# A change to a kernel

A Trainium2 kernel in Tile. Each change is traced through the code before it is run; then its result is given, and at the end why.

## The inputs

From the reference program:

~~~python
D_MODEL = 1024
BATCH = 1
SEQ = 2048
DEPTH = 2
DEC_BATCH = 8
DEC_SEQ = 4
PAST_LEN = 4096
PAGE_SIZE = 128
N_MIXERS = 2
N_ATTN_LAYERS = (DEPTH + N_MIXERS - 1) // N_MIXERS
N_RWKV_LAYERS = DEPTH // N_MIXERS
N_META = 16
RMS_EPS = 1e-6
A_HEADS = 16
A_KV_HEADS = 4
A_GROUP = A_HEADS // A_KV_HEADS
A_HEAD_DIM = 64
A_WIDTH = A_HEADS * A_HEAD_DIM
A_KV_WIDTH = A_KV_HEADS * A_HEAD_DIM
WINDOW = 128
BLOCK = 128
N_BUCKETS = 32
MAX_DISTANCE = 128
R_HEAD_DIM = 64
R_HEADS = D_MODEL // R_HEAD_DIM
R_WIDTH = R_HEADS * R_HEAD_DIM
DECAY_LORA = 64
ICLR_LORA = 64
GN_EPS = 64e-5
N_SHIFT_MIX = 6
kernel_name = "hybrid_swa_sink_rwkv7_step"
_drawn_inputs = setup_inputs
def setup_inputs(seed: int = 0) -> dict:
    key = jax.random.key(seed)
    ks = jax.random.split(key, 32)
    nrm = jax.random.normal
    f32 = jnp.float32
    NA, NR = N_ATTN_LAYERS, N_RWKV_LAYERS
    return {
        "x_prompt": nrm(ks[0], (BATCH, SEQ, D_MODEL), f32),
        "x_sample": nrm(ks[1], (DEC_BATCH, DEC_SEQ, D_MODEL), f32),
        "cache_win_k": nrm(ks[2], (NA, DEC_BATCH, min(WINDOW, PAST_LEN), A_KV_HEADS, A_HEAD_DIM), f32),
        "cache_win_v": nrm(ks[3], (NA, DEC_BATCH, min(WINDOW, PAST_LEN), A_KV_HEADS, A_HEAD_DIM), f32),
        "state_wkv": 0.3 * nrm(ks[4], (NR, DEC_BATCH, R_HEADS, R_HEAD_DIM, R_HEAD_DIM), f32),
        "state_shift": nrm(ks[5], (NR, DEC_BATCH, D_MODEL), f32),
        "meta_tokens": nrm(ks[6], (N_META, D_MODEL), f32),
        "rel_bias_table": 0.5 * nrm(ks[7], (N_BUCKETS, A_HEADS), f32),
        "norm_gain": 1.0 + 0.05 * nrm(ks[8], (DEPTH, D_MODEL), f32),
        "final_gain": 1.0 + 0.05 * nrm(ks[9], (D_MODEL,), f32),
        "attn_w_in": nrm(ks[10], (NA, D_MODEL, 2 * A_WIDTH + 2 * A_KV_WIDTH), f32) * D_MODEL ** -0.5,
        "attn_sinks": 0.5 * nrm(ks[11], (NA, A_HEADS), f32),
        "attn_w_out": nrm(ks[12], (NA, A_WIDTH, D_MODEL), f32) * A_WIDTH ** -0.5,
        "rwkv_mu": jax.random.uniform(ks[13], (NR, N_SHIFT_MIX, D_MODEL), f32),
        "rwkv_w_in": nrm(ks[14], (NR, 4, D_MODEL, R_WIDTH), f32) * D_MODEL ** -0.5,
        "rwkv_w0": -1.0 + 0.5 * nrm(ks[15], (NR, R_WIDTH), f32),
        "rwkv_w1": nrm(ks[16], (NR, D_MODEL, DECAY_LORA), f32) * D_MODEL ** -0.5,
        "rwkv_w2": 0.5 * nrm(ks[17], (NR, DECAY_LORA, R_WIDTH), f32) * DECAY_LORA ** -0.5,
        "rwkv_a0": 0.5 * nrm(ks[18], (NR, R_WIDTH), f32),
        "rwkv_a1": nrm(ks[19], (NR, D_MODEL, ICLR_LORA), f32) * D_MODEL ** -0.5,
        "rwkv_a2": 0.5 * nrm(ks[20], (NR, ICLR_LORA, R_WIDTH), f32) * ICLR_LORA ** -0.5,
        "rwkv_k_k": 0.85 + 0.05 * nrm(ks[21], (NR, R_WIDTH), f32),
        "rwkv_k_a": 1.0 + 0.05 * nrm(ks[22], (NR, R_WIDTH), f32),
        "rwkv_r_k": 0.1 * nrm(ks[23], (NR, R_HEADS, R_HEAD_DIM), f32),
        "rwkv_ln_gamma": 1.0 + 0.05 * nrm(ks[24], (NR, R_WIDTH), f32),
        "rwkv_ln_beta": 0.02 * nrm(ks[25], (NR, R_WIDTH), f32),
        "rwkv_w_out": nrm(ks[26], (NR, R_WIDTH, D_MODEL), f32) * R_WIDTH ** -0.5,
    }
def setup_inputs(seed=0):
    import zlib
    import numpy as np
    out = dict(_drawn_inputs(seed))
    spreads = {}
    factors = {'attn_sinks': 8.0, 'rwkv_k_k': 4.482, 'rwkv_ln_gamma': 2.707, 'rwkv_ln_beta': 6.633}
    for name, (base, spread) in spreads.items():
        noise = np.random.default_rng([zlib.crc32(name.encode()), seed]).standard_normal(out[name].shape)
        drawn = base * np.exp(spread * noise) if base else spread * noise
        out[name] = __import__('jax').numpy.asarray(drawn.astype(out[name].dtype))
    for name, factor in factors.items():
        out[name] = (out[name] * factor).astype(out[name].dtype)
    return out
~~~

## The kernel

This version passes the check below. Parts that the changes do not touch are left out, as marked.

~~~python
import math
from contextlib import ExitStack
import numpy as np
import concourse.bass as bass
import concourse.tile as tile
from concourse import mybir
from concourse._compat import with_exitstack
F32 = mybir.dt.float32
F16 = mybir.dt.float16
I32 = mybir.dt.int32
AF = mybir.ActivationFunctionType
ALU = mybir.AluOpType
AX = mybir.AxisListType
PSUM = bass.MemoryType.PSUM
DRAM = bass.MemoryType.DRAM
P = 128
D = 1024
KC = 8
NB = 8
# ... lines 20 to 24 left out
def tile_hybrid_step(ctx: ExitStack, tc: tile.TileContext, a, o, c):
    nc = tc.nc
    v_, s_, g_, t_ = nc.vector, nc.scalar, nc.gpsimd, nc.tensor
# ... lines 28 to 31 left out
    def act(out, in_, func=AF.Identity, **kw):
        return s_.activation(out=out, in_=in_, func=func, **kw).ins
    def tt(e, out, in0, in1, op):
        return e.tensor_tensor(out=out, in0=in0, in1=in1, op=op).ins
    def stt(out, in0, scalar, in1, op0, op1):
        v_.scalar_tensor_tensor(out=out, in0=in0, scalar=scalar, in1=in1, op0=op0, op1=op1)
    def dma(out, in_):
        return nc.sync.dma_start(out=out, in_=in_).ins
    cst = ctx.enter_context(tc.tile_pool(name="cst", bufs=1))
    dram = ctx.enter_context(tc.tile_pool(name="dram", bufs=1, space=DRAM))
    dramr = ctx.enter_context(tc.tile_pool(name="dramr", bufs=3, space=DRAM))
    HS = [(0, slice(0, 64)), (1, slice(64, 128))]
# ... lines 44 to 63 left out
    v_d = scratch("v", lambda t: [ntok(t), 2, 512])
# ... lines 65 to 69 left out
    bk_d = per_block("bk", lambda n: [P, KC, n // 32, 64])
    ar_d = per_block("ar", lambda n: [P, n // 32, KC, 64])
# ... lines 72 to 76 left out
    def rms_scale(pool, x, n, junk):
        ssq = pool.tile([P, 1], F32, name="ssq", bufs=2)
        if isinstance(junk, list):
            part = pool.tile([P, 2], F32, name="part", bufs=2)
# ... lines 81 to 144 left out
    def out_rows(kp, ch):
        cols = slice(ch * 512, ch * 512 + 512)
# ... lines 147 to 156 left out
        ch, kp = i // 4, i % 4
# ... lines 158 to 168 left out
    ws_r = wrx.enter_context(tc.tile_pool(name="wsr", bufs=1, side="right", reuse_waits="tile"))
# ... lines 170 to 184 left out
        for ch in range(2):
# ... lines 186 to 190 left out
    with ExitStack() as ph:
        smp = ph.enter_context(tc.tile_pool(name="smp", bufs=1))
        cs = ph.enter_context(tc.tile_pool(name="c0", bufs=1))
        big = ph.enter_context(tc.tile_pool(name="big0", bufs=2))
        wk = ph.enter_context(tc.tile_pool(name="wk0", bufs=1))
# ... lines 196 to 200 left out
        def load_x(b):
            res = []
            for t in blocks[b]:
                if b < 2:
                    room = wk.tile([P, 2, D], F32, name="room", tag=("gT", "qp")[b], bufs=2)
                    res.append((t, load_rows(big, t, room[:, 0]), room[:, 1]))
                else:
                    res.append((t, load_rows(big, t, big.tile([P, D], F32, name="x", tag="xr")), None))
# ... lines 209 to 234 left out
        def keys_values(b, x, prev=None):
# ... lines 236 to 244 left out
            for half in range(2):
# ... lines 246 to 249 left out
                to = slice(112 if b == 0 else P, kp.shape[-1])
# ... lines 251 to 254 left out
            vts = {}
            for t in blocks[b]:
                n, off = ntok(t), place[t][1]
                vt = wk.tile([P, 256], F32, name="vt", tag="vt", bufs=6)
# ... lines 259 to 264 left out
        def queries(b, x):
# ... lines 266 to 268 left out
            for gs in groups(nb):
# ... lines 270 to 272 left out
                sl = slice(gs[0], gs[-1] + 1)
# ... lines 274 to 280 left out
        def gates(b, x):
            nb = width[b]
            gT = wk.tile([P, KC, nb], F32, name="gT", tag="gT", bufs=2)
            for x_, gs in enumerate(groups(nb)):
# ... lines 285 to 287 left out
                sl = slice(gs[0], gs[-1] + 1)
# ... lines 289 to 327 left out
        w_g = [load_block(ws, big, ("big", "xr")[i % 2], pair_cols(1536, i), [KC, P], f"wg{i}", gain0, f"ws{12 + i}", late=i%2) for i in range(8)]
# ... lines 329 to 337 left out
        v_.tensor_scalar(out=sinks, in0=sinks, scalar1=8.0, scalar2=None, op0=ALU.mult)
# ... lines 339 to 347 left out
        def softmax(s, rows, nh, w, sk):
# ... lines 349 to 353 left out
            es = wk.tile([P, 16], F32, name="es", bufs=3)
# ... lines 355 to 501 left out
        for b in range(nblk):
            if b < 2:
                (kf, kp, vts), qp = front[b], qps[b]
            else:
                kf, kp, vts = keys_values(b, xb[b], kp)
# ... lines 507 to 521 left out
            if b + 1 == nblk:
                w_o = [reload(2, i, f"ws{i}") for i in range(8)]
# ... lines 524 to 564 left out
        v_.tensor_copy(out=kt_o.rearrange("p (i c) -> p i c", i=2), in_=ktm[:, 0:2, :])
# ... lines 566 to 570 left out
    wp = wpx.enter_context(tc.tile_pool(name="w1", bufs=1, reuse_waits="tile"))
    wc = wrx.enter_context(tc.tile_pool(name="wc", bufs=1, side="right", reuse_waits="tile"))
# ... lines 573 to 592 left out
    order = [min(1, nblk - 1), 0] + list(range(2, nblk))
# ... lines 594 to 596 left out
    def load_consts():
# ... lines 598 to 606 left out
        v_.tensor_scalar(out=k_k, in0=k_k, scalar1=-1.0, scalar2=None, op0=ALU.mult)
        k_a = vec("k_a", "rwkv_k_a")
        k_b = wp.tile([P, KC, 1], F32, name="k_b")
        v_.tensor_scalar(out=k_b, in0=k_a, scalar1=-0.5, scalar2=1.0, op0=ALU.mult, op1=ALU.add)
        k_h = wp.tile([P, KC, 1], F32, name="k_h")
        v_.tensor_scalar(out=k_h, in0=k_a, scalar1=0.5, scalar2=None, op0=ALU.mult)
        rk = wp.tile([P, KC, 1], F32, name="rk")
        dma(rk[:, :, 0], a["rwkv_r_k"][0].rearrange("(g e) d -> (e d) g", e=2))
        sels = wp.tile([P, 2, KC, 32], F32, name="sels")
# ... lines 616 to 624 left out
        l2t = wp.tile([P, 2, 2, 256], F16, name="l2t")
# ... lines 626 to 629 left out
    with ExitStack() as ph:
        big = ph.enter_context(tc.tile_pool(name="big1", bufs=4, reuse_waits="tile"))
        wk = ph.enter_context(tc.tile_pool(name="wk1", bufs=1, reuse_waits="tile"))
# ... lines 633 to 711 left out
        held = tc.issue_after(st_["load"])
# ... lines 713 to 748 left out
        for b in range(nblk):
# ... lines 750 to 753 left out
            if b == order[0]:
                with tc.issue_after(st_["load"]):
                    w2h, w2l, k_k, k_b, k_h, sel, rsel, fold, rst, rst0, l2s = load_consts()
                prs = [mix_pair(wk, x, xn, st_["dx"], width[b], rk_place(x)) for x in range(2)]
            for _ in range(-(-8 // nblk)):
                if loads:
                    loads.pop(0)()
    idle = lambda: iter(())
    PRE = min(3, len(units) - 1)
    nbuf = {"L": 6, "BK": 4, "Z": 4}
    class Unit:
        pass
    def begin(idx, t, off, n, kind):
        u = Unit()
        u.idx, u.t, u.off, u.n, u.kind = idx, t, off, n, kind
        u.nch = n // 32
        u.np = (u.nch + 1) // 2
        u.cols = slice(off, off + n)
# ... lines 772 to 777 stand in the diff
            room = wl.tile([P, 2, 2 * KC * 64], F32, name="rooml", tag="L", bufs=nbuf["L"])
            u.spare = room[:, 1, 512:768].rearrange("p (g v) -> p g v", v=64)
            u.BKs = room[:, 1, 0:512].rearrange("p (h g c x) -> p h g c x", h=2, g=4, c=1)
        for half in range(2):
            hs = slice(half * 4, half * 4 + 4)
            BK = es.tile([P, 4, 4, 64], F32, name="BK", tag="BK", bufs=nbuf["BK"]) if u.kind == "p" else u.BKs[:, half]
            dma(BK, bk_d[u.blk][:, hs, u.c0:u.c0 + u.nch, :])
            u.BK.append(BK)
        for c2 in range(u.np):
            if u.kind == "p":
                L = wl.tile([P, 2, 2, KC, 64], F32, name="L", tag="L", bufs=nbuf["L"])
            else:
                L = room[:, 0].rearrange("p (e c g x) -> p e c g x", e=2, c=1, g=KC)
            u.L.append(L)
            w, c0 = min(2, u.nch - 2 * c2), u.c0 + 2 * c2
            for e, ps_ in HS:
                dma(L[ps_, e].rearrange("p c g x -> p (c g x)"), ar_d[u.blk][ps_, c0:c0 + w].rearrange("p c g x -> p (c g x)"))
            yield 0.8
    us = [begin(i, *x) for i, x in enumerate(units[:-1])]
    for i, u in enumerate(us):
        u.next = us[i + 1] if i + 1 < len(us) else None
    sample = begin(len(us), *units[-1])
# ... lines 800 to 804 left out
    v_.tensor_copy(out=smk_a, in_=smk_s[:, 0:32])
# ... lines 806 to 810 left out
    def scores(u, c2):
        nch = u.nch
        mk = smk_s if u.kind == "s" else smk
        w = min(2, nch - 2 * c2)
        L = u.L[c2]
        pss = banks(u)
        for g in range(KC):
            for cc in range(w):
                for e, ps_ in HS:
                    u.scored = mm(pss[e][64 * cc:64 * cc + 64, g, :], u.BK[g // 4][ps_, g % 4, 2 * c2 + cc, :], L[ps_, e, cc, g, :], True, True)
        for cc in range(w):
            r0 = 64 * cc
            for e in range(2):
                la = u.LAs[32 * (1 - e):32 * (1 - e) + 32, :, 2 * c2 + cc]
                sc = pss[e][r0:r0 + 32, :, 0:32].rearrange("p (h g) i -> p h g i", h=2)
                if u.kind == "s":
                    for half in range(2):
                        tt(v_, la[:, half], sc[:, half], smk_a[r0:r0 + 32, None, :].broadcast_to([32, 4, 32]), ALU.mult)
                else:
                    act(la, sc)
        for cc in range(w):
            r0 = 64 * cc
            for e in range(2):
                tt(v_, L[OS[e], e, cc], pss[e][r0:r0 + 64], mk[r0:r0 + 64, None, :].broadcast_to([64, KC, 64]), ALU.mult)
    def inverse(u, room=None, ln=None):
        nch = u.nch
        nl = nch * 16
        la_d = dramr.tile([2, nl // 2, 32, 32], F32, name="la_d", tag=f"la_d{nch}")
        u.tt_d = tt_d = dramr.tile([32, 4, 4 * nch * 32], F32, name="tt_d", tag=f"tt_d{nch}")
# ... lines 840 to 842 left out
        eng = v_ if u.idx == 1 else g_
        if u.kind == "m":
            room = wl.tile([P, 2, 32 * 32], F32, name="roomm", tag="L", bufs=nbuf["L"])
        if room is not None:
            LA = room[:, 0].rearrange("p (j i) -> p j i", i=32)
            XX = room[:, 1].rearrange("p (a k i) -> p a k i", a=2, i=32)
        else:
            LA = wk.tile([P, 32, 32], F32, name="LA", tag="LA", bufs=2)
            XX = None
        if XX is None:
            X = wk.tile([P, 16, 32], F32, name="X", tag="X", bufs=2)
            XT = wk.tile([P, 16, 32], F32, name="XT", tag="XT")
        else:
            X, XT = XX[:, 0], XX[:, 1]
        if ln is None:
            ln = wp.tile([P, 32], F32, name="ln", tag=("mu", "rst0")[u.idx % 2])
        if nch < 4:
            g_.memset(LA, 0.0)
            g_.memset(ln, 1.0)
        for hh in range(2):
            dma(LA[hh * 64:hh * 64 + nl], la_d.rearrange("e l j i -> (e l) j i"))
            dma(ln[hh * 64:hh * 64 + nl], ln_d[u.idx].rearrange("q c g i -> (q c g) i"))
        tt(eng, LA, LA, ln.unsqueeze(2).broadcast_to([P, 32, 32]), ALU.mult)
        dma(X, c["laneid"])
        low = 16 if u.kind == "m" else 0
# ... lines 868 to 873 stand in the diff
                shape = [P, ks.stop - ks.start, w]
                if shape[1] <= 0:
                    continue
                tt(eng, XT[:, ks, :w], LA[:, j:j + 1, j + 1:j + 1 + w].broadcast_to(shape), X[:, ks, j:j + 1].broadcast_to(shape), ALU.mult)
                tt(eng, X[:, ks, j + 1:j + 1 + w], X[:, ks, j + 1:j + 1 + w], XT[:, ks, :w], ALU.add)
        for eng, k0, k1 in reversed(cut):
            u.inverted = tt(eng, X[:, k0:k1], X[:, k0:k1], ln[:, None, :].broadcast_to([P, k1 - k0, 32]), ALU.mult)
        for hh in range(2):
            dma(tt_d[hh:32:2].rearrange("k q (l i) -> (q l) k i", i=32), X[hh * 64:hh * 64 + nl])
    def fill(gen, budget):
        while budget > 0:
            x = next(gen, None)
            if x is None:
# ... lines 887 to 890 left out
    with ExitStack() as ph:
        wk = ph.enter_context(tc.tile_pool(name="wk2", bufs=1, reuse_waits="tile"))
# ... lines 893 to 921 left out
        def scaled(b, i0, ps, span, pes, sq, rkh):
            us, off, n, kind = span
            nch, c0 = n // 32, off // 32
            gs, cols = slice(i0, i0 + 2), slice(off, off + n)
# ... lines 926 to 1016 left out
        for x, b in enumerate(order):
# ... lines 1018 to 1028 left out
            for i0 in range(0, 8, 2):
# ... lines 1030 to 1044 left out
                sq = wk.tile([P, 2, nb], F32, name="sq", tag="sq", bufs=1)
# ... lines 1046 to 1048 left out
                sums = [(i0, sq, rkh)]
                if b == order[0]:
                    for i in range(i0, i0 + 2):
                        cols = slice((i // 4) * 512, (i // 4) * 512 + 512)
                        w_vv.append(load_block(wv, ws, f"ws{2 + i % 2}", [(whole, rw[2][:, 2 * (i % 4):2 * (i % 4) + 2, cols])],
# ... lines 1054 to 1056 left out
            if follow is None:
                if delay:
                    todo.append((b, prv))
# ... lines 1060 to 1062 left out
                es = wrx.enter_context(tc.tile_pool(name="es", bufs=1, side="right", reuse_waits="tile"))
                wl = wrx.enter_context(tc.tile_pool(name="wl", bufs=1, side="right", reuse_waits="tile"))
                for u in us[:PRE]:
                    for _ in load_vectors(u):
                        pass
                if nblk > 2:
                    banks = lambda u: [pd.tile([P, KC, 64], F32, name="pz", tag="pd") for _ in range(2)]
                    las = wk.tile([P, 2048], F32, name="las", tag="dx", bufs=1)
                    room1 = wk.tile([P, 2, 1024], F32, name="room1", tag="xn", bufs=1)
                    for i, x0, room in ((1, 0, room1), (0, 1024, None)):
                        u = us[i]
# ... lines 1074 to 1080 stand in the diff
            if not (delay and follow is None):
                todo.append((b, prv))
            if not (delay and follow in (None, order[-1])):
                for tb, pv in todo:
                    for t in blocks[tb]:
                        for _ in values(t, pv):
                            pass
# ... lines 1088 to 1092 left out
                head_sums(hp, *y)
            norms(b, hp)
    with ExitStack() as ph:
        lt = ph.enter_context(tc.tile_pool(name="lt", bufs=1, reuse_waits="tile"))
        zs = ph.enter_context(tc.tile_pool(name="zs", bufs=1, reuse_waits="tile"))
        wk = ph.enter_context(tc.tile_pool(name="wk3", bufs=1, reuse_waits="tile"))
        cs = ph.enter_context(tc.tile_pool(name="c3", bufs=1, reuse_waits="tile"))
# ... lines 1100 to 1106 stand in the diff
            places = ((pr, "Y0"), (pr, "Y1")) if u.idx < PRE and early[0] % 2 else ((pz, "pz"), (pz, "pz"))
            return [place_.tile([P, KC, 64], F32, name="pz", tag=tag) for place_, tag in places]
        w_g, w_o = [], []
        def load_w(m, dst, key, part):
            for i in range(2 * part, 2 * part + 2):
                w = (ws_l if m == 0 else wv).tile([P, 2, 2, 512], F16, name=f"{key}{i}", tag=f"ws{(i + 4) % 8}" if m == 0 else f"wvv{i}")
                dma(w, wsp_d[m][i])
                dst.append(w)
        def late_consts():
            for dst, key in ((lng, "rwkv_ln_gamma"), (lnb, "rwkv_ln_beta")):
                gv = a[key].rearrange("o (g e d) -> o e g d", e=2, d=64)
                for e in range(2):
                    dma(dst[:, e], gv[:, e].broadcast_to([P, 8, 64]))
            dma(fg, a["final_gain"].rearrange("(o d) -> o d", o=1).broadcast_to([P, D]))
        LSs = []
        for i in range(4):
            st = wp.tile([P, 2, KC, 64], F32, name=f"LS_{i}", tag=f"xq{i}")
            for e, es_ in HS:
                act(st[es_, e], ident[es_, None, es_].broadcast_to([64, KC, 64]))
            LSs.append(st)
        Zs = [(zs if i > 1 else wp).tile([P, 2, KC, 64], F32, name=f"Z_{i}", tag=("w2h", "w2l", "Z_2", "Z_3")[i]) for i in range(nbuf["Z"])]
        for e in range(2):
            for i in range(nbuf["Z"]):
                g_.memset(Zs[i][OS[e].start:OS[e].start + 32, e], 0.0)
        lng = lt.tile([P, 2, 8, 64], F32, name="lng")
        lnb = lt.tile([P, 2, 8, 64], F32, name="lnb")
# ... lines 1133 to 1141 stand in the diff
                u.pe = room[:, 128:192].rearrange("p (g c) -> p g c", c=8)
            else:
                u.pe = wk.tile([P, KC, u.nch], F32, name="pe", tag="pe", bufs=4)
            dma(u.pe, pe_d[u.idx])
# ... lines 1146 to 1162 stand in the diff
        MARK = -1
        def new_Z(u, ch):
            Z = Zs[Zcount[0] % nbuf["Z"]]
            Zcount[0] += 1
            for e in range(2):
                load_v(u, ch, e, Z)
            return Z
        def load_v(u, ch, e, Z):
            b0, r0 = OS[e].start, u.off + ch * 32
            anchors["SP"] = dma(Z[b0 + 32:b0 + 64, e].rearrange("p g d -> p (g d)"), v_d[u.t][r0:r0 + 32, e, :])
        LScount = [0]
        over = []
        def keys(u, c2):
            w = min(2, u.nch - 2 * c2)
            if u.kind == "s":
                u.LS[c2] = [u.room[:, 1]]
            else:
                u.LS[c2] = [LSs[(LScount[0] + cc) % 4] for cc in range(w)]
                LScount[0] += 2
            for half in range(2):
                hs = slice(half * 4, half * 4 + 4)
                ps = pz.tile([P, 4, 2, 64], F32, name="kt", tag="pz")
                for j in range(4):
                    t_.transpose(out=ps[:w * 64, j].rearrange("p e d -> p (e d)"),
                                 in_=u.BK[half][:, j, 2 * c2:2 * c2 + w, :].rearrange("p c x -> p (c x)"), identity=ident)
                for cc in range(w):
                    for e in range(2):
                        act(u.LS[c2][cc][OS[e], e, hs, :], ps[cc * 64:cc * 64 + 64, :, e, :])
# ... lines 1191 to 1199 left out
        def released():
            st = ExitStack()
            for x in anchors.values():
                st.enter_context(tc.issue_after(x))
            return st
        def run(gen, budget=None, to=None):
            with released():
                while budget is None or budget > 0:
                    x = next(gen, None)
                    if x is None or (x == MARK and to == MARK):
                        return
                    if budget is not None and x != MARK:
                        budget -= x
        def chain(u, ch):
            Z, L, LS = u.Z[ch], u.L[ch // 2][:, :, ch % 2], u.LS[ch // 2][ch % 2]
            C = [pr.tile([P, 2, 4, 64], F32, name="C", tag=f"C{gh}", bufs=1) for gh in range(2)]
            R0s = wp.tile([P, 4, 64], F32, name="R0s", tag="l1_1")
            head = ExitStack()
            for i in range(4):
                for gh in (1, 0):
                    for e in (1, 0):
                        gr, q0 = gh * 4 + i, quad(e, gh)
                        m = mm(C[0][q0:q0 + 32, 0, i, :], L[:, e, gr, 0:32], Z[:, e, gr, :], True, True)
                        if (i, gh, e) == (0, 1, 1):
                            head.enter_context(tc.issue_after(m))
            head.close()
            anchors["PE"] = m
            anchors["ACT"] = act(R0s, C[0][:, 0])
            if ch + 1 < u.nch:
                Zn = new_Z(u, ch + 1)
                u.Z.append(Zn)
            elif u.next is not None:
                Zn = new_Z(u.next, 0)
                u.next.Z.append(Zn)
            else:
                Zn = None
            yield
            anchors["PE"], anchors["ACT"] = solve(u, ch, Z, R0s, C[1][:, 0])
            yield
            for gh in range(2):
                Sp = C[gh][:, 1]
                gs = slice(4 * gh, 4 * gh + 4)
                for gr in range(4 * gh, 4 * gh + 4):
                    for e, ps_ in HS:
                        anchors["PE"] = mm(Sp[ps_, gr % 4, :], LS[:, e, gr, :], Z[:, e, gr, :], True, True)
                if Zn is None:
                    if gh == 0:
                        u.S = wl.tile([P, KC, 64], F32, name="S", tag="L", bufs=nbuf["L"])
                    tt(v_, u.S[:, gs], Sp, u.pe[:, gs, ch:ch + 1].broadcast_to([P, 4, 64]), ALU.mult)
                else:
                    for e, ps_ in HS:
                        anchors["DVE"] = tt(v_, Zn[ps_, e, gs], Sp[ps_], u.pe[ps_, gs, ch:ch + 1].broadcast_to([64, 4, 64]), ALU.mult)
        def outputs(u, ch):
            if ch % 2 == 0:
                return
            if ch == 1:
                u.Y = []
            x = ch // 2
            Y = pr.tile([P, KC, 64], F32, name=f"Y{x}", tag=f"Y{x}", bufs=1)
            u.Y.append(Y)
            head = ExitStack()
            for gr in range(KC):
                for c_ in (ch, ch - 1):
                    for e in range(2):
                        q0 = 64 * e + 32 * (c_ % 2)
                        m = mm(Y[q0:q0 + 32, gr, :], u.L[x][:, e, c_ % 2, gr, 32:64], u.Z[c_][:, e, gr, :], True, True)
                        if (gr, c_, e) == (0, ch, 0):
                            head.enter_context(tc.issue_after(m))
            head.close()
        def sample_chain(u):
            sw = a["state_wkv"][0].rearrange("(bp b2) (g e) v k -> b2 v g bp e k", b2=2, e=2)
            so = o["new_wkv_s"][0].rearrange("(bp b2) (g e) v k -> b2 v g bp e k", b2=2, e=2)
            Z, L = u.Z[0], u.L[0][:, :, 0]
            ysum = wk.tile([32, 2, KC, 64], F32, name="ysum", tag="LAs", bufs=1)
            R0s = u.spare
            room = [es.tile([P, 2, NB * 64], F32, name=f"room{i}", tag="BK", bufs=nbuf["BK"]) for i in range(2)]
# ... lines 1276 to 1278 left out
            def old_state(gr, ps):
                sl = sls[gr % 2]
# ... lines 1281 to 1307 left out
            LS = u.LS[0][0]
            room = [wk.tile([P, 2, NB * 64], F32, name="room", tag="LA", bufs=2) for _ in range(2)]
# ... lines 1310 to 1329 left out
        def new_state(u, old_state, ums, outs, so, Z, LS):
# ... lines 1331 to 1336 left out
            for gr in range(KC):
                ST = old_state(gr, bank())
                um = ums[gr % 2]
                for e in range(2):
                    tt(v_, um[OS[e]], Z[OS[e], e, gr, None, :].broadcast_to([64, NB, 64]),
                       bmk[OS[e]].unsqueeze(2).broadcast_to([64, NB, 64]), ALU.mult)
                Sp = bank().rearrange("p a b -> p (a b)")
                for e, ps_ in HS:
                    mm(Sp[ps_], LS[OS[e], e, gr, :], um[OS[e]].rearrange("p b v -> p (b v)"), True, True)
                tt(v_, ST, ST, Sp.rearrange("p (b v) -> p b v", v=64), ALU.add)
                tt(v_, ST, ST, u.pe[:, gr, :].unsqueeze(2).broadcast_to([P, NB, 64]), ALU.mult)
# ... lines 1348 to 1350 left out
                sl = outs[gr % 2]
                act(sl.rearrange("p b e k -> p (b e k)"), ps.rearrange("p a b -> p (a b)"))
                for b2 in range(2):
                    for e in range(2):
                        g_.dma_start(out=so[b2, :, gr, :, e], in_=sl[b2 * 64:b2 * 64 + 64, :, e])
                if gr % 2 == 1:
                    yield 0.8
        def group_norm(u):
            n = u.n
            if u.kind == "s":
                u.ytm = u.Ys
            else:
                u.ytm = lt.tile([P, 2, 8, 64], F32, name="ytm", tag="ytm", bufs=1)
            y = u.ytm[:n].rearrange("p e g d -> p (e g) d")
# ... lines 1365 to 1402 stand in the diff
            yield from gate_dense(u, ch)
            yield MARK
            yield from gate_mul(u, ch)
        def gate_dense(u, ch, room=None):
            n = u.n
            if ch == 0:
                u.yp, u.gate_room = [], room
                bi, off = place[u.t]
                u.xg = wk.tile([P, KC // 2, 2, 2, n], F16, name="xg", tag="xg", bufs=1)
                dma(u.xg.rearrange("p q h u n -> p (q h u) n"),
                    xg_d[bi].rearrange("p q h u n -> p (q h u) n")[:, :, off + u.off:off + u.off + n])
# ... lines 1414 to 1420 stand in the diff
            n = u.n
            hs = slice(4 * ch, 4 * ch + 4)
            gt = u.gt if u.gate_room is None else u.gate_room[:, ch]
            g4 = gt[:n].rearrange("p (g e d) -> p g e d", e=2, d=64)
            tt(v_, g4, g4, u.ytm[:n, :, hs, :].rearrange("p e g d -> p g e d"), ALU.mult)
            yps = pf.tile([P, 4, n], F32, name="yps", tag="pd")
            for j in range(4):
                t_.transpose(out=yps[:, j, :], in_=gt[:n, j * P:(j + 1) * P], identity=ident[:n, :n])
            if u.kind == "p":
                yp = wk.tile([P, 2, 4, n], F16, name="yp", tag="yp", bufs=2)
            else:
                if ch == 0:
                    u.yps = wp.tile([P, 2, 2, 4, n], F16, name="yps", tag="rst")
                yp = u.yps[:, ch]
            act(yp[:, 0], yps, scale=1.0 / WSC)
            stt(yp[:, 1], yps, 1.0 / WSC, yp[:, 0], ALU.mult, ALU.subtract)
            u.yp.append(yp)
            yield 0.5
        def project_out(u, ch):
            n, t = u.n, u.t
            if ch == 0:
                u.h1 = lt.tile([P, D], F32, name="h1", tag="h1", bufs=1)
                u.ssq = wk.tile([P, 2], F32, name="ssq2", bufs=2)
                dma(u.h1[:n], h1_d[t] if t else h1_d[0][32:64])
            h1 = u.h1
            sl = slice(ch * 512, (ch + 1) * 512)
            ps = pf.tile([P, 512], F32, name="po", tag="pd")
            yield from dense_steps(ps[:n], lambda kc, part: w_o[ch * 4 + kc // 2][:, kc % 2, part, :],
# ... lines 1449 to 1462 stand in the diff
                else:
                    dma(o["y_prompt"][0, (t - 1) * P:t * P, :], h1)
        def sample_all():
            yield from elementwise(sample)
            sample.room = wl.tile([P, 2, 2, KC, 64], F32, name="rooms", tag="L", bufs=nbuf["L"])
            Z = sample.room[:, 0]
# ... lines 1469 to 1471 left out
            sample.Z.append(Z)
            yield from sample_chain(sample)
            yield from group_norm(sample)
        for i in (1, 0, 2)[:PRE]:
            gen2 = elementwise(us[i])
            for _ in range(1) if i == 2 else gen2:
                with tc.issue_after(us[1].inverted) if i == 2 else ExitStack():
                    next(gen2, None)
        anchors["PE"] = us[PRE - 1].scored
        Z0 = new_Z(us[0], 0)
        for e, ps_ in HS:
            g_.memset(Z0[ps_, e], 0.0)
        us[0].Z.append(Z0)
        for part in range(2):
            load_w(0, w_g, "wg", part)
        keys(us[0], 0)
        if len(us) > 1:
            keys(us[1], 0)
        front = sample_all()
        def both():
            yield from front
            yield from sample.update
# ... lines 1494 to 1507 stand in the diff
            if u.next is not None and (u is us[0] or ch == 3):
                keys(u.next, 1)
            if u.next is not None and ch == 2:
                keys(u.next, 0)
            next(ahead, None)
            if last:
                for _ in ahead:
                    pass
        for i, u in enumerate(us):
            pe, ew = [idle()] * 4, [idle()] * 4
# ... lines 1518 to 1528 stand in the diff
                if (i, ch) == (2, 0) or len(us) == 1:
                    late_consts()
                rec = chain(u, ch)
# ... lines 1532 to 1537 stand in the diff
                run(ew[ch], 1.8)
                run(pe[ch], VB.get((i, ch), (1.2, 1.9))[1])
                if i == 0 and PRE > 2:
                    with released(), tc.issue_after(us[1].inverted):
                        for _ in gen2:
                            pass
                next(rec, None)
                if ch == 1:
                    run(ew[ch])
                elif ch == 0:
                    run(ew[ch], 2.0)
                if i < 2:
                    run(pe[ch], VB.get((i, ch), (0, 0, 1.2))[2])
                else:
                    run(pe[ch], to=MARK)
                    rests.append(pe[ch])
                if u.next is None and ch == 3:
                    after_rhs()
                    room = es.tile([P, 2, 512], F32, name="gts", tag="BK", bufs=nbuf["BK"])
                    run(gate_dense(u, 0, room))
                    run(gate_dense(u, 1, room))
                if (i, ch) == (1, 1):
                    run(rest_v)
                for part in PLAN.get((i, ch), ()):
# ... lines 1562 to 1591 left out
        for _ in rest():
# ... lines 1593 to 1625 left out
    same = (jj[:, None] // 4 == t32[None, :] // 4).astype(f)
# ... lines 1627 to 1641 left out
    out["headsel"] = hs
    out["fold"] = (np.arange(P)[:, None] % 32 == np.arange(16)[None, :]).astype(f)
    return out
def _outs(seq):
    return [("y_prompt", (1, seq, D)), ("y_sample", (8, 4, D)), ("new_k_p", (1, 1, 128, 4, 64)),
            ("new_v_p", (1, 1, 128, 4, 64)), ("new_wkv_p", (1, 1, 16, 64, 64)), ("new_shift_p", (1, 1, D)),
            ("new_k_s", (1, 8, 128, 4, 64)), ("new_v_s", (1, 8, 128, 4, 64)), ("new_wkv_s", (1, 8, 16, 64, 64)),
# ... lines 1649 to 1655 stand in the diff
        arrays["in_" + name] = x
        a[name] = nc.dram_tensor("in_" + name, x.shape, mybir.dt.from_np(x.dtype), kind="ExternalInput").ap()
    for name, x in _consts().items():
        x = np.ascontiguousarray(x)
        arrays["c_" + name] = x
        c[name] = nc.dram_tensor("c_" + name, x.shape, mybir.dt.from_np(x.dtype), kind="ExternalInput").ap()
    outs = _outs(inputs["x_prompt"].shape[1])
    for name, shape in outs:
        o[name] = nc.dram_tensor("out_" + name, shape, F32, kind="ExternalOutput").ap()
    with tile.TileContext(nc, schedule_with_timeline_sim=True) as tc:
        tile_hybrid_step(tc, a, o, c)
    return nc, arrays, ["out_" + name for name, _ in outs]
# ... lines 1668 to 1672 left out
~~~

## The check

Each version is built for the chip and then run in the instruction-level simulator with its race detector on. The run must end, and the outputs must be finite and agree with the reference within bounds. A version can fail by a data race, a semaphore race, a deadlock, NaN or inf, wrong values, a read of memory that it has not written, or a refusal by the build. The simulator fills memory that was never written with NaN and refuses most reads of bytes that still belong to an earlier tile. Tile gives a tile its slot at its first write; tiles of one tag take their slots in the order in which the code first writes them, while other ready work may be reordered; a deadlock over slots is found when the kernel is built. The race detector takes semaphore waits and drains, with what follows from them, as order. Queue order serves between TensorE's matmuls and transposes, except in the row-tile case below; on another engine it does not order a compute instruction's write after an earlier compute instruction's read, whatever the distance. It also counts as data races, when nothing orders them, two engines on one PSUM bank and 32-partition quadrant, reads included; two matmuls from different row tiles of one tiling mode into one bank and quadrant; and two Pool instructions in which different Q7 cores both read or both write the same 16 partitions, the cores being counted from each operand's start partition. A wait on an engine's compute instruction covers its earlier compute instructions. Most reads of SBUF or PSUM bytes last written under another tensor's name are refused, padding included.

## Change 1, to the kernel above

~~~diff
--- before.py
+++ after.py
@@ -772,6 +772,18 @@
         u.Z, u.LS, u.L, u.tt_d = [], [None, None], [], None
         u.blk, u.c0 = place[t][0], (place[t][1] + off) // 32
         return u
+    def load_BK(u):
+        u.BK, u.L = [], []
+        for half in range(2):
+            BK = es.tile([P, 4, 4, 64], F32, name="BK", tag="BK", bufs=nbuf["BK"])
+            dma(BK, bk_d[u.blk][:, half * 4:half * 4 + 4, u.c0:u.c0 + u.nch, :])
+            u.BK.append(BK)
+    def load_L(u, c2):
+        L = wl.tile([P, 2, 2, KC, 64], F32, name="L", tag="L", bufs=nbuf["L"])
+        w, c0 = min(2, u.nch - 2 * c2), u.c0 + 2 * c2
+        for e, ps_ in HS:
+            dma(L[ps_, e].rearrange("p c g x -> p (c g x)"), ar_d[u.blk][ps_, c0:c0 + w].rearrange("p c g x -> p (c g x)"))
+        return L
     def load_vectors(u):
         u.BK, u.L = [], []
         if u.kind != "p":
@@ -868,6 +880,8 @@
         part = {2: 16}.get(u.idx, 0)
         cut = [(v_, 0, part), (g_, part, 16)] if 0 < part < 16 else [(v_, 0, 16)] if part else [(eng, 0, 16)]
         for j in range(low, 31):
+            if j in (8, 16, 23):
+                yield
             w = 3 - j % 4 if u.kind == "s" else 31 - j
             for eng, k0, k1 in cut if w else ():
                 ks = slice(max(low // 2, k0), min(j // 2 + 1, k1))
@@ -1074,7 +1088,8 @@
                         u.LAs = las[:64, x0:x0 + 256 * u.nch].rearrange("p (h c g i) -> p h c g i", h=2, g=4, i=32)
                         for c2 in range(u.np):
                             scores(u, c2)
-                        inverse(u, room, las[:, x0 + 1024 - 32:x0 + 1024] if i == 0 else las[:, 1536:1568])
+                        for _ in inverse(u, room, las[:, x0 + 1024 - 32:x0 + 1024] if i == 0 else las[:, 1536:1568]):
+                            pass
             if follow is not None:
                 xn, dx, l1, l2 = inputs(follow)
                 prs = [mix_pair(wk, x, xn, dx, width[follow], rk_place(x)) for x in range(2)]
@@ -1100,7 +1115,6 @@
         pz = ph.enter_context(tc.tile_pool(name="pz", bufs=2, space=PSUM, reuse_waits="tile"))
         pf = ph.enter_context(tc.tile_pool(name="pf", bufs=2, space=PSUM, reuse_waits="tile"))
         pr = ph.enter_context(tc.tile_pool(name="pr", bufs=1, space=PSUM, reuse_waits="tile"))
-        SQ = 2
         early = [0]
         def banks(u):
             early[0] += 1
@@ -1133,9 +1147,7 @@
         fg = zs.tile([P, D], F32, name="fg")
         def quad(e, gh):
             return 32 * (1 - e + 2 * gh)
-        def elementwise(u):
-            load = idle() if u.L else load_vectors(u)
-            next(load, None)
+        def small_loads(u):
             if u.kind == "s":
                 room = wp.tile([P, 192], F32, name="TTs", tag="l1_0")
                 u.TT = room[:, 0:128].rearrange("p (c g i) -> p c g i", c=1, i=32)
@@ -1146,17 +1158,26 @@
             if u.kind != "m":
                 u.bont = wk.tile([P, 16], F32, name="bont", tag="bont", bufs=4)
                 dma(u.bont[:u.n], bo_d[u.idx])
+        def new_LAs(u):
+            u.LAs = wk.tile([64, 2, u.nch, 4, 32], F32, name="LAs", tag="LAs", bufs=1)
+        def load_TT(u):
+            if u.kind != "s":
+                u.TT = wp.tile([P, u.nch, 4, 32], F32, name="TT", tag=("sels", "l2t")[u.idx % 2])
+            for gh in range(2):
+                dma(u.TT[64 * gh:64 * gh + 64].rearrange("p c g i -> p (c g i)"), u.tt_d[:, gh:4:2].rearrange("k q x -> q k x"))
+        def elementwise(u):
+            load = idle() if u.L else load_vectors(u)
+            next(load, None)
+            small_loads(u)
             if u.tt_d is None:
-                u.LAs = wk.tile([64, 2, u.nch, 4, 32], F32, name="LAs", tag="LAs", bufs=1)
+                new_LAs(u)
                 for c2 in range(u.np):
                     scores(u, c2)
                     next(load, None)
                     yield 0.8
-                inverse(u)
-            if u.kind != "s":
-                u.TT = wp.tile([P, u.nch, 4, 32], F32, name="TT", tag=("sels", "l2t")[u.idx % 2])
-            for gh in range(2):
-                dma(u.TT[64 * gh:64 * gh + 64].rearrange("p c g i -> p (c g i)"), u.tt_d[:, gh:4:2].rearrange("k q x -> q k x"))
+                for _ in inverse(u):
+                    pass
+            load_TT(u)
             yield 0.8
         Zcount = [0]
         anchors = {}
@@ -1365,38 +1386,51 @@
             mean = wk.tile([P, 16], F32, name="mean", tag="mean", bufs=2)
             var = wk.tile([P, 16], F32, name="var", tag="var", bufs=2)
             bc = lambda x: x[:n].unsqueeze(2).broadcast_to([n, 16, 64])
-            for e in range(2):
-                v_.tensor_reduce(out=mean[:n, e * 8:e * 8 + 8], in_=u.Y[e][:n], axis=AX.X, op=ALU.add)
-                yield 0.6
-            v_.tensor_scalar(out=mean[:n], in0=mean[:n], scalar1=1.0 / 64, scalar2=None, op0=ALU.mult)
-            if u.kind == "s":
+            vts = []
+            if u.kind != "s":
                 for e in range(2):
-                    tt(v_, u.ytm[:n, e], u.Y[e][:n], mean[:n, e * 8:e * 8 + 8].unsqueeze(2).broadcast_to([n, 8, 64]), ALU.subtract)
-            else:
-                for x in range(2):
-                    for e, ps_ in HS:
+                    vt = wk.tile([P, 8, 64], F32, name="vt", tag="vt", bufs=2)
+                    dma(vt.rearrange("p g d -> p (g d)"), v_d[u.t][u.cols, e, :])
+                    vts.append(vt)
+                yield MARK
+            for x in range(2):
+                ms_ = mean[:n, x * 8:x * 8 + 8]
+                v_.tensor_reduce(out=ms_, in_=u.Y[x][:n], axis=AX.X, op=ALU.add)
+                v_.tensor_scalar(out=ms_, in0=ms_, scalar1=1.0 / 64, scalar2=None, op0=ALU.mult)
+                for e, ps_ in HS:
+                    if u.kind == "s" and e == 0:
+                        tt(v_, u.ytm[:n, x], u.Y[x][:n], ms_.unsqueeze(2).broadcast_to([n, 8, 64]), ALU.subtract)
+                    elif u.kind != "s":
                         tt(v_, u.ytm[64 * x:64 * x + 64, e], u.Y[x][ps_],
                            mean[ps_, x * 8:x * 8 + 8].unsqueeze(2).broadcast_to([64, 8, 64]), ALU.subtract)
-                    yield 0.9
+                yield 2.3
+                if vts and x == 0:
+                    for e in range(2):
+                        tt(v_, vts[e], vts[e], u.bont[:n, 8 - e * 8:16 - e * 8].unsqueeze(2).broadcast_to([n, 8, 64]), ALU.mult)
+                    yield MARK
             for e in range(2):
-                ysq = wk.tile([P, 8, 64], F32, name="ysq", tag="ysq", bufs=SQ)
+                ysq = u.Y[e] if u.kind != "s" else wk.tile([P, 8, 64], F32, name="ysq", tag="vt", bufs=2)
                 act(ysq[:n], u.ytm[:n, e], AF.Square)
                 v_.tensor_reduce(out=var[:n, e * 8:e * 8 + 8], in_=ysq[:n], axis=AX.X, op=ALU.add)
                 yield 0.6
             with tc.high_priority(offset=5000):
                 g_.tensor_scalar(out=var[:n], in0=var[:n], scalar1=1.0 / 64, scalar2=64e-5, op0=ALU.mult, op1=ALU.add)
                 tt(g_, var[:n], var[:n], mhalf[:n], ALU.pow)
+            yield MARK
             tt(v_, y, y, bc(var), ALU.mult)
             yield 1.1
             yf = u.ytm[:n]
             tt(v_, yf, yf, lng[:n], ALU.mult)
-            yield 1.1
+            yield MARK
             tt(v_, yf, yf, lnb[:n], ALU.add)
             yield 1.1
             for e in range(2):
-                vt = wk.tile([P, 8, 64], F32, name="vt", tag="ysq", bufs=SQ)
-                dma(vt[:n].rearrange("p g d -> p (g d)"), v_d[u.t][u.cols, e, :])
-                tt(v_, vt[:n], vt[:n], u.bont[:n, 8 - e * 8:16 - e * 8].unsqueeze(2).broadcast_to([n, 8, 64]), ALU.mult)
+                if vts:
+                    vt = vts[e]
+                else:
+                    vt = wk.tile([P, 8, 64], F32, name="vt", tag="vt", bufs=2)
+                    dma(vt[:n].rearrange("p g d -> p (g d)"), v_d[u.t][u.cols, e, :])
+                    tt(v_, vt[:n], vt[:n], u.bont[:n, 8 - e * 8:16 - e * 8].unsqueeze(2).broadcast_to([n, 8, 64]), ALU.mult)
                 tt(v_, u.ytm[:n, e], u.ytm[:n, e], vt[:n], ALU.add)
                 yield 1.2
         def gate(u, ch):
@@ -1414,7 +1448,7 @@
             ps = pf.tile([P, 512], F32, name="pd", tag="pd")
             yield from dense_steps(ps[:n], lambda kc, part: w_g[ch * 4 + kc // 2][:, kc % 2, part, :],
                                    lambda kc, part: u.xg[:, kc // 2, part, kc % 2, :])
-            u.gt = gt = wk.tile([P, 512], F32, name="gt", tag="ysq", bufs=SQ) if room is None else room[:, ch]
+            u.gt = gt = wk.tile([P, 512], F32, name="gt", tag="gt", bufs=1) if room is None else room[:, ch]
             act(gt[:n], ps[:n], AF.Tanh, scale=0.5 / WSC)
             stt(gt[:n], gt[:n], 1.0, ps[:n], ALU.add, ALU.mult)
         def gate_mul(u, ch):
@@ -1449,14 +1483,14 @@
                                    lambda kc, part: u.yp[kc // 4][:, part, kc % 4, :])
             stt(h1[:n, sl], ps[:n], 0.5 / WSC, h1[:n, sl], ALU.mult, ALU.add)
             yield MARK
-            sq = wk.tile([P, 512], F32, name="sq", tag="ysq", bufs=SQ)
-            act(sq[:n], h1[:n, sl], AF.Square, accum_out=u.ssq[:n, ch:ch + 1])
+            act(ps[:n], h1[:n, sl], AF.Square, accum_out=u.ssq[:n, ch:ch + 1])
             if ch == 1:
                 ms = wk.tile([P, 2], F32, name="ms2", bufs=2)
                 with tc.high_priority(offset=5000):
                     g_.tensor_scalar(out=ms[:n], in0=u.ssq[:n], scalar1=1.0 / D, scalar2=0.5e-6, op0=ALU.mult, op1=ALU.add)
                     tt(g_, ms[:n, 0:1], ms[:n, 0:1], ms[:n, 1:2], ALU.add)
                     tt(g_, ms[:n, 0:1], ms[:n, 0:1], mhalf[:n, 0:1], ALU.pow)
+                yield MARK
                 stt(h1[:n], h1[:n], ms[:n, 0:1], fg[:n], ALU.mult, ALU.mult)
                 if t == 0:
                     dma(o["y_sample"].rearrange("b t d -> (b t) d"), h1[:32])
@@ -1494,14 +1528,94 @@
         background = both()
         room_v[0] = pf
         PLAN = {(1, 2): [2], (1, 3): [3], (2, 0): [4], (2, 1): [5], (2, 2): [6], (2, 3): [7]}
-        side, rests = [], []
+        side, rests, marked = [], [], []
+        tails, seen = {}, []
+        def in_order():
+            traced = nc.cur_bb.bb.instructions
+            if seen:
+                start = next(k for k in reversed(range(len(traced))) if traced[k] is seen[0]) + 1
+                for x in traced[start:]:
+                    if x.engine in (mybir.EngineType.DVE, mybir.EngineType.Activation, mybir.EngineType.Pool):
+                        if x.engine in tails:
+                            tc.add_manual_dep(x, tails[x.engine].name, mybir.DependencyInfo(
+                                mybir.DependencyClass.NoSync, mybir.DependencyReason.DATA), reason="in order")
+                        tails[x.engine] = x
+            seen[:] = [traced[-1]]
+        def steady(i, u, pe):
+            prev, s = us[i - 1], us[i + 2]
+            norm = norms_.pop(prev.idx, None)
+            if norm is None:
+                norm = group_norm(prev)
+                run(norm, to=MARK)
+                run(norm, to=MARK)
+            if i == 2:
+                in_order()
+            for ch in range(4):
+                if (i, ch) == (2, 0):
+                    late_consts()
+                rec = chain(u, ch)
+                next(rec)
+                after_rhs()
+                if ch in (1, 2):
+                    with released():
+                        if ch == 1:
+                            new_LAs(s)
+                        else:
+                            outputs(u, 1)
+                        scores(s, ch - 1)
+                run(pe[ch], 1.2)
+                next(rec)
+                with released():
+                    if ch == 0:
+                        if i > 2:
+                            keys(u, 1)
+                        first = L0s.pop(s.idx, None)
+                        load_BK(s)
+                        s.L.append(first or load_L(s, 0))
+                        small_loads(s)
+                    if ch == 1:
+                        s.L.append(load_L(s, 1))
+                    if ch == 3:
+                        keys(u.next, 0)
+                        if i + 3 < len(us):
+                            L0s[i + 3] = load_L(us[i + 3], 0)
+                        inv[s.idx] = inverse(s)
+                        next(inv[s.idx])
+                    elif us[i + 1].idx in inv:
+                        next(inv[i + 1], None)
+                        if ch == 2:
+                            load_TT(us[i + 1])
+                if ch < 3:
+                    run(norm, to=MARK)
+                else:
+                    norms_[u.idx] = group_norm(u)
+                    run(norms_[u.idx], to=MARK)
+                    run(norms_[u.idx], to=MARK)
+                run(pe[ch], 1.9)
+                next(rec, None)
+                run(pe[ch], to=MARK)
+                rests.append(pe[ch])
+                if ch == 1 and i > 2:
+                    marked.append(pe[ch])
+                for part in PLAN.get((i, ch), ()):
+                    with released():
+                        load_w(*((0, w_g, "wg", part) if part < 4 else (1, w_o, "wo", part - 4)))
+                in_order()
+            side.append(lambda: outputs(u, 3))
+        norms_, L0s, inv = {}, {}, {}
         def after_rhs():
-            for gen in rests:
-                run(gen)
+            for gen in list(rests):
+                rests.remove(gen)
+                if gen in marked:
+                    run(gen, to=MARK)
+                    marked.remove(gen)
+                    rests.append(gen)
+                else:
+                    run(gen)
             with released():
                 for fn in side:
                     fn()
-            del side[:], rests[:]
+            del side[:]
         def side_work(u, ch, ahead, last):
             if u.kind == "p":
                 outputs(u, ch)
@@ -1518,11 +1632,14 @@
             if i > 2:
                 pe[0], pe[1] = project_out(us[i - 2], 0), project_out(us[i - 2], 1)
             if i > 1:
-                norm = group_norm(us[i - 1])
-                ew[0] = ew[1] = norm
                 pe[2], pe[3] = gate(us[i - 1], 0), gate(us[i - 1], 1)
             if i < 2:
                 pe = [rest_v] * 4
+            if 1 < i < len(us) - 2:
+                steady(i, u, pe)
+                continue
+            if i > 1:
+                ew[0] = ew[1] = norms_.pop(i - 1, None) or group_norm(us[i - 1])
             soon = i + 3 if i < 1 else i + 2
             ahead = elementwise(us[soon]) if soon < len(us) and i != 1 else idle()
             for ch in range(u.nch):
@@ -1532,6 +1649,13 @@
                 with released() if i == 0 else ExitStack():
                     next(rec)
                 after_rhs()
+                if i + 1 in inv and i > 1:
+                    with released():
+                        if ch == 0:
+                            keys(u, 1)
+                        next(inv[i + 1], None)
+                        if ch == 2:
+                            load_TT(us[i + 1])
                 run(ew[ch], 1.2)
                 run(pe[ch], VB.get((i, ch), (1.2, 1.9))[0])
                 next(rec)
@@ -1649,7 +1773,7 @@
             ("new_shift_s", (1, 8, D))]
 def build(inputs):
     import concourse.bacc as bacc
-    nc = bacc.Bacc("TRN2", target_bir_lowering=False, num_devices=1, dynamic_dma_scratch_size=4096)
+    nc = bacc.Bacc("TRN2", target_bir_lowering=False, num_devices=1, dynamic_dma_scratch_size=2048)
     arrays, a, c, o = {}, {}, {}, {}
     for name in _INS:
         x = np.ascontiguousarray(inputs[name])
~~~

### Trace

1. Hunks in order.
 - Adds `load_BK` (tag `BK`, 4 slots) and `load_L` (tag `L`, 6 slots).
 - Makes `inverse` a generator that yields at j = 8, 16 and 23; the early caller drains it.
 - Drops `SQ`; splits `elementwise` into `small_loads`, `new_LAs` and `load_TT`.
 - Rewrites `group_norm`: new `vt` tag (2 slots), squares into `u.Y[e]` in PSUM, new MARK points.
 - Gives `gt` its own tag with 1 slot; `project_out` squares into its `pd` bank and yields one more MARK.
 - Adds `in_order`, `steady`, `marked`, and a new `after_rhs`; the main loop sends 1 < i < len(us)-2 to `steady`, and its tail advances `inv`.
 - Cuts the DMA scratch size from 4096 to 2048.

2. `inverse` trips. In `steady` at ch 3, `next(inv[s.idx])` stops at j = 8. In the following unit ch 0 reaches 16, ch 1 reaches 23, and ch 2 ends it, tt_d DMA included; only then does `load_TT(us[i + 1])` read `tt_d`. `inv[s.idx]` has key i+2, and the next unit asks for `us[i + 1].idx`, the same number. For i = 15 the main loop repeats the three calls for key 16. Every output of `inverse` is traced before its reader, so this order stands.

3. Are there enough `L` and `BK` slots? At ch 0 of unit i, `keys(u, 1)` is the last reader of us[i].BK for i > 2, and `load_BK(s)` comes right after it: us[i+1] holds 2, s takes 2, 4 in all. At ch 3 `load_L(us[i + 3], 0)` is a seventh live `L`, counting two each for i, i+1 and i+2. The oldest is us[i].L[0], last read by `outputs(u, 1)` at ch 2 and chain ch 1, both traced earlier. The DMA waits and then proceeds.

4. PSUM. `act(ps[:n], h1[:n, sl], AF.Square, accum_out=...)` writes fp32 into a bank that the DVE `stt` has just read, so the tile dependency orders ACT after DVE; a 4-byte ScalarE write to PSUM is what the Trainium skill's PSUM page allows. `ysq = u.Y[e]` is written after both x trips have read Y[0] and Y[1], and ytm holds the differences by then. The next unit's Y0 is first written at its ch 2, later than the squares in its ch 0. Legal operands, ordered accesses.

5. `group_norm` markers for a prompt unit. MARK 1 follows the vt loads. MARK 2 follows trip x = 0, which includes `tt(v_, u.ytm[64 * x:64 * x + 64, e], u.Y[x][ps_], ...)`, and the `vts` products. MARK 3 follows the pow and MARK 4 the `lng` product. In `steady` at ch 3, `norms_[u.idx] = group_norm(u)` is run to MARK twice, so the first write of us[i]'s `ytm` is traced there. The rest runs at ch 0, 1 and 2 of unit i+1. Y[1] is read only after `side` has run `outputs(u, 3)` in `after_rhs` at ch 0, so the list has two entries in time.

6. Is the old `ytm` free by then? The tile is `u.ytm = lt.tile([P, 2, 8, 64], F32, name="ytm", tag="ytm", bufs=1)`: one slot. Its other reader is `gate_mul`: `tt(v_, g4, g4, u.ytm[:n, :, hs, :]...)`. In unit i, `pe[2], pe[3] = gate(us[i - 1], 0), gate(us[i - 1], 1)`. By hand for i = 2:
 - ch 2: `run(pe[2], to=MARK)` ends gate_dense of half 0; `rests` holds pe[2].
 - ch 3: `after_rhs` runs gate_mul(us[1], 0); `run(pe[3], 1.2)` starts gate_dense of half 1; then group_norm(us[2]) writes the new `ytm`; then `run(pe[3], 1.9)`, and `run(pe[3], to=MARK)` stops before gate_mul; `rests.append(pe[3])`.
 - i = 3, ch 0: `after_rhs` runs gate_mul(us[1], 1), a read of us[1].ytm.

 The last reader of the old tile is thus traced one chunk after the first write of the new one. Before the change the norm of us[i-1] began at ch 0 of unit i, after `after_rhs` had finished the earlier gate_mul.

7. Could the 1.2 budget already carry pe[3] past its MARK? A budget run does not stop at MARK. The yields of `dense_steps` are left out. The product covers 8 kc with split fp16 parts and 512 columns. At about 0.216 µs per warm isolated matmul by the skill's TensorE page, 16 or more matmuls are about 3.5 µs, if yields are microseconds. The three portions 1.2, 1.9 and to=MARK fit that size. So pe[3] almost surely has not reached gate_mul before the new norm.

8. Could the scheduler simply move gate_mul ahead of the new `ytm` write? Left free, it could: the slot is given at first write and other ready work may be reordered. But `in_order` walks the instructions traced since its previous call and, for DVE, ACT and Pool, does `tc.add_manual_dep(x, tails[x.engine].name, ... NoSync ...)`, chaining each to the previous one of its engine. `tails` survives from unit 2 to unit 3. Both instructions are DVE: the us[2] `ytm` write at i = 2 ch 3, and gate_mul(us[1], 1) at i = 3 ch 0. The second must follow the first in DVE order. The first needs the slot, whose release depends on every accessor of us[1].ytm, the second included. That is a cycle over one slot.

9. Does anything break the cycle? `released()` only adds later-than edges. `in_order` is called after each ch of `steady`, so both ends are covered for i = 2 to 13. Nothing in the printed lines gives `ytm` a second slot.

10. Remaining places. `vt`: the old pair ends at ch 2 and the new pair loads at ch 3, so two slots suffice. `gt` with one slot: half 0 is consumed in `after_rhs` before half 1's gate_dense. TT tags alternate by idx, and us[i-1].TT is done before us[i+1].TT loads. `marked`: pe[1] stops at its second MARK at ch 2 and finishes at ch 3, with its `pd` bank already read. The SBUF total cannot be formed: `vt` replaces `ysq`, `gt` adds 2 KiB, and the scratch cut returns some.

11. Weighing. The cycle over `ytm` arises on every schedule, since both edges are fixed at trace time, and it is met while the kernel is built. The one unseen line is the cost of `dense_steps`; only a very cheap product would spare the kernel. The forecast is that the build finds a deadlock over the single `ytm` slot.

Verdict before the run: it deadlocks (chance of passing: 17 in 100).

### Result

The version deadlocked.

~~~text
DeadlockException: Deadlock detected!
Tile BK_20712 (needed by I-20713, InstDMACopy from kernel.py::39) is waiting for a slot of tag 'BK' (without tag= or offset=, a tile's tag is its name) of pool 'es' (bufs=4); all of that tag's slots are held by BK_19464, BK_19466, BK_20100, BK_20102.
Tile ytm_20542 (needed by I-20551, InstTensorTensor from kernel.py::35) is waiting for a slot of tag 'ytm' (without tag= or offset=, a tile's tag is its name) of pool 'lt' (bufs=1); all of that tag's slots are held by ytm_19989.
If the tiles on a line above must be live at the same time, raise bufs= for their tag or give some of them another tag.
  line 1794, in kernel: nc, arrays, outs = build(inputs)
  line 1789, in build: with tile.TileContext(nc, schedule_with_timeline_sim=True) as tc:
~~~

## Trying a fix

Steps 6 and 8 found it: I-20551 is the DVE `ytm` write of step 8, and ytm_19989 is the tile held for `gate_mul`. BK_20712 only waits behind that stall. The write must follow `after_rhs`; postponing it needs no second 4 KiB slot.

~~~diff
--- before.py
+++ after.py
@@ -1587,8 +1587,9 @@
                             load_TT(us[i + 1])
                 if ch < 3:
+                    if ch == 0 and i > 2:
+                        run(norm, to=MARK)
                     run(norm, to=MARK)
                 else:
                     norms_[u.idx] = group_norm(u)
-                    run(norms_[u.idx], to=MARK)
                     run(norms_[u.idx], to=MARK)
                 run(pe[ch], 1.9)
~~~

At ch 3 only the `vt` loads are traced; the first `ytm` write follows the last `gate_mul` in `after_rhs` of the next ch 0. Unit 2 keeps its two opening runs. MARK 3 is still reached at ch 0, before Y0 is rewritten at ch 2. `bont` lives longer, four prompt tiles at once, which its four slots hold. No space is added. Left-out lines or a later fault hidden by this deadlock remain the risk. Chance of passing: 80 in 100.

The patched version passed the check.

The patched version passed, so the `ytm` cycle is gone; it was not run on a chip. It cures the fault: the first write now follows the old tile's last read. `BK` was left alone, which bears out that its wait was downstream. Given up is the place at ch 3 of the x = 0 mean, subtraction and `vts` products; only the subtraction touches `ytm`, so more moved than needed. The check reported no other fault.

## Why change 1 failed

The deciding rule is that a slot is released after every accessor of its old tile, while `in_order` makes a DVE instruction wait for those traced before it. A new first write on DVE that is traced before the old tile's last read on DVE therefore cannot start with one slot. Both halves stand in the code: `bufs=1` and the `add_manual_dep` chain.

In the passing kernel the norm of us[i-1] began with `run(ew[ch], 1.2)` at ch 0, after `after_rhs` had finished the earlier `gate_mul`, and there was no `in_order`.

On a chip. The build stops while the instructions are being ordered, so no program exists and nothing reaches a chip.

The trace in hindsight. Steps 6 and 8 decided it.

Step 9 agrees with step 2. Key 16 needs `inv[s.idx]` with s = us[i + 2], so i = 14 is still steady. The write at ch 3 of unit i and the read at ch 0 of unit i + 1 are then both in `steady` for i = 2 to 13. The unit list is left out, so these numbers rest on step 2's key.

Step 7 rested on the left-out `dense_steps` and a guess about its budget. The first result settles that doubt, since a `ytm` write is the stuck one. Step 3 found four `BK` slots enough, and the patched version passes with that count unchanged.

To carry over. When a per-engine order is pinned to the traced order, check for each tag that the last access to the tile whose slot a new tile takes is traced before the new tile's first write, wherever that order would make the access wait for the write.
